# A change to a kernel

A Trainium2 kernel in Tile. Each change is traced through the code before it is run; then its result is given, and at the end why.

## The inputs

From the reference program:

~~~python
D_MODEL = 1024
BATCH = 1
SEQ = 1024
DEPTH = 1
HEAD_DIM = 64
HEADS_PER_GROUP = 8
DILATED_GROUPS = ((128, 1), (512, 4), (2048, 16))
N_GROUPS = len(DILATED_GROUPS)
N_ATTN_HEADS = N_GROUPS * HEADS_PER_GROUP
ATTN_W = N_ATTN_HEADS * HEAD_DIM
ATTN_OUT_W = HEADS_PER_GROUP * HEAD_DIM
BLOCK = 128
REL_BUCKETS = 32
REL_MAX_DISTANCE = 2048
CONV_CHANNELS = D_MODEL
CONV_WIDTH = 31
FFN_HIDDEN = -(-8 * D_MODEL // (3 * 256)) * 256
IN_W = 3 * ATTN_W + 2 * CONV_CHANNELS + 2 * D_MODEL
RMS_EPS = 1e-6
LN_EPS = 1e-5
NEG_INF = -1e30
kernel_name = "hybrid_dilated_attn_conformer_conv_gated_block"
_drawn_inputs = setup_inputs
def setup_inputs(seed: int = 0) -> dict:
    key = jax.random.key(seed)
    ks = jax.random.split(key, 20)
    f32 = jnp.float32
    def nrm(k, shape, scale):
        return jax.random.normal(k, shape, f32) * scale
    def gain(k, shape):
        return 1.0 + 0.05 * jax.random.normal(k, shape, f32)
    return {
        "x": jax.random.normal(ks[0], (BATCH, SEQ, D_MODEL), f32),
        "rel_bias_table": nrm(ks[1], (REL_BUCKETS, N_ATTN_HEADS), 0.2),
        "g_pre_mix": gain(ks[2], (DEPTH, D_MODEL)),
        "w_in": nrm(ks[3], (DEPTH, D_MODEL, IN_W), D_MODEL ** -0.5),
        "b_glu": nrm(ks[4], (DEPTH, 2 * CONV_CHANNELS), 0.02),
        "w_dw": nrm(ks[5], (DEPTH, CONV_WIDTH, CONV_CHANNELS), CONV_WIDTH ** -0.5),
        "b_dw": nrm(ks[6], (DEPTH, CONV_CHANNELS), 0.02),
        "g_conv_ln": gain(ks[7], (DEPTH, CONV_CHANNELS)),
        "b_conv_ln": nrm(ks[8], (DEPTH, CONV_CHANNELS), 0.02),
        "w_conv_out": nrm(ks[9], (DEPTH, CONV_CHANNELS, D_MODEL), CONV_CHANNELS ** -0.5),
        "b_conv_out": nrm(ks[10], (DEPTH, D_MODEL), 0.02),
        "w_attn_out": nrm(ks[11], (DEPTH, ATTN_OUT_W, D_MODEL), ATTN_OUT_W ** -0.5),
        "w_mix_out": nrm(ks[12], (DEPTH, D_MODEL, D_MODEL), D_MODEL ** -0.5),
        "g_post_mix": gain(ks[13], (DEPTH, D_MODEL)),
        "g_pre_ffn": gain(ks[14], (DEPTH, D_MODEL)),
        "w_ffn_in": nrm(ks[15], (DEPTH, D_MODEL, 2 * FFN_HIDDEN), D_MODEL ** -0.5),
        "w_ffn_out": nrm(ks[16], (DEPTH, FFN_HIDDEN, D_MODEL), FFN_HIDDEN ** -0.5),
        "g_post_ffn": gain(ks[17], (DEPTH, D_MODEL)),
    }
def setup_inputs(seed=0):
    import zlib
    import numpy as np
    out = dict(_drawn_inputs(seed))
    spreads = {}
    factors = {'b_glu': 3.046, 'b_conv_ln': 3.637}
    for name, (base, spread) in spreads.items():
        noise = np.random.default_rng([zlib.crc32(name.encode()), seed]).standard_normal(out[name].shape)
        drawn = base * np.exp(spread * noise) if base else spread * noise
        out[name] = __import__('jax').numpy.asarray(drawn.astype(out[name].dtype))
    for name, factor in factors.items():
        out[name] = (out[name] * factor).astype(out[name].dtype)
    return out
~~~

## The kernel

This version passes the check below. Parts that the changes do not touch are left out, as marked.

~~~python
from contextlib import ExitStack
from collections import deque
import math
import concourse.bass as bass
import concourse.tile as tile
from concourse import mybir
from concourse._compat import with_exitstack
F32 = mybir.dt.float32
F32R = mybir.dt.float32r
F16 = mybir.dt.float16
BF16 = mybir.dt.bfloat16
I32 = mybir.dt.int32
AF = mybir.ActivationFunctionType
OP = mybir.AluOpType
AX = mybir.AxisListType
T = 1024
D = 1024
KT = 8
H = 512
FF = 2816
FT = FF // 128
# ... lines 22 to 26 left out
ROOT = 1 / 32
# ... lines 28 to 31 left out
TINY, W_TOP, H_TOP, A_TOP = 2.0 ** -60, 2.0 ** -13, 256.0, 2.0 ** -13
# ... lines 33 to 36 left out
PLAIN = 2
# ... lines 38 to 45 left out
def f(ap):
    return ap if ap.dtype == F16 else ap.bitcast(F32)
class Build:
    def __init__(self, ctx, tc, aps):
        self.tc, self.nc = tc, tc.nc
        self.__dict__.update(aps)
        self.small = ctx.enter_context(tc.tile_pool(name="small", bufs=1))
# ... lines 53 to 59 left out
        self.jobs, self.sent, self.queued = [], 0, 0
        self.f16, self.pre, self.planned, self.scale, self.peak = set(), set(), set(), {}, {}
        self.wsplit = self.nc.vector
    def slot(self, dt=F32, shape=None):
        self.uid += 1
        return self.pool.tile(shape or [128, 1024], dt, tag="b", bufs=NSLOT, name=f"b{self.uid}")
# ... lines 66 to 68 left out
    def half(self, dt=F32, shape=None):
        self.uid += 1
        return self.pool.tile(shape or [128, 512], dt, tag="c", bufs=NHALF, name=f"c{self.uid}")
# ... lines 72 to 79 left out
    def bank(self, tag="g"):
        self.uid += 1
        return self.psum.tile([128, 512], F32, tag=tag, bufs=self.tags[tag], name=f"p{self.uid}")
    def tiny(self, n, tag, bufs, dt=F32):
        self.uid += 1
        return self.small.tile([128, n], dt, tag=tag, bufs=bufs, name=f"{tag}{self.uid}")
    def power(self, dst, src):
        self.nc.vector.tensor_scalar(dst.bitcast(I32), src.bitcast(I32), 0x7F800000, None, op0=OP.bitwise_and)
    def peaks(self, i):
        nc = self.nc
        m = self.tiny(2, "pk", 4)
# ... lines 91 to 97 stand in the diff
        if n == 2:
            self.nc.scalar.activation(p, m[:, 0:1], AF.Identity, bias=m[:, 1:2])
        else:
            self.nc.scalar.copy(p, m[:, 0:1])
        return p
    def bound(self, a, p):
        nc = self.nc
        ps = self.bank(self.stag)
        nc.tensor.matmul(ps[:, 0:1], self.ones16, p, start=True, stop=True)
# ... lines 107 to 112 stand in the diff
        a, w, u = t[:, 0:1], t[:, 1:2], t[:, 2:5]
        self.bound(a, self.peak.pop(i))
        nc.vector.reciprocal(w, a)
        nc.vector.tensor_scalar(u, self.unscale[i >= self.fi0], a, None, op0=OP.mult)
# ... lines 117 to 122 stand in the diff
    def input_scales(self):
        nc = self.nc
# ... lines 125 to 139 stand in the diff
            g = self.small.tile([128, 8], F32, name=f"hg{e}")
            nc.vector.tensor_scalar(g, self.col8(c), t[:, 1:2], None, op0=OP.mult)
            self.gain.append(g)
            self.unscale.append(t[:, 2:5])
            self.top.append(t[:, 1:2])
    def early_scales(self, groups):
        nc = self.nc
        m = self.small.tile([128, 24], F32, name="em")
        t = self.small.tile([128, 5], F32, name="cs")
        self.conv_bias = self.small.tile([128, 8], F32, name="cb")
        for c, x, k in ((0, C_GLN, 32), (1, C_BLN, 1)):
            nc.scalar.activation(self.junk[:, :8], self.col8(x), AF.Square, scale=k * A_TOP, accum_out=m[:, c:c + 1])
        pa = self.total(m[:, 0:2], 2)
        yield 6
        self.bound(t[:, 0:1], pa)
        nc.vector.reciprocal(t[:, 1:2], t[:, 0:1])
        yield 2
        todo = [(e, j) for e, jobs in enumerate(groups) for j in jobs]
        x, ends = None, {len(jobs) + 2 + sum(len(y) for y in groups[:e]): e for e, jobs in enumerate(groups)}
        for n in range(2, len(todo) + 3):
            if x is not None:
                nc.scalar.activation(self.junk, x, AF.Square, scale=W_TOP, accum_out=m[:, n - 1:n])
            x = None
            if n < len(todo) + 2:
                x = self.slot()
                nc.sync.dma_start(x, self.jobs[todo[n - 2][1]][0])
            yield 3
            if n in ends:
                jobs = groups[ends[n]]
                r = self.tiny(1, "er", 2)
                nc.vector.tensor_reduce(r, m[:, n - len(jobs):n], AX.X, OP.add)
                yield 1
                p = self.total(r, 1)
                yield 6
                u = self.small.tile([128, 5], F32, name=f"es{ends[n]}")
                self.bound(u[:, 0:1], p)
                nc.vector.reciprocal(u[:, 1:2], u[:, 0:1])
                nc.vector.tensor_scalar(u[:, 2:5], self.unscale[0], u[:, 0:1], None, op0=OP.mult)
                for j in jobs:
# ... lines 179 to 183 left out
        nc.vector.tensor_scalar(self.conv_bias, self.col8(C_BCO), t[:, 1:2], w, op0=OP.mult, op1=OP.mult)
        nc.vector.tensor_scalar(self.vun, self.scale[groups[0][0]][1], 1 / (KEEP * P_TOP), None, op0=OP.mult)
        self.act_scale, self.conv_un = t[:, 1:2], t[:, 4:5]
    stag = "s"
    def col8(self, c):
        return self.par[:, c:c + 8]
    def bg(self, g):
        e = [g, 0]
        self.gens.append(e)
        return e
    ticks, conv_sums = 0, False
    def later(self, n, step):
        self.plan.setdefault(self.ticks + n, []).append(step)
    def tick(self):
        self.ticks += 1
        for step in self.plan.pop(self.ticks, ()):
# ... lines 200 to 202 left out
        for e in list(self.gens):
            if e[1] > 0:
                e[1] -= 1
                continue
# ... lines 207 to 211 left out
    def beat(self):
        if self.fine is None:
            return
        self.credit += self.RATE
        while self.credit >= 1 and self.fine is not None:
            self.credit -= 1
            if next(self.fine, self) is self:
                self.fine = None
    T, sums = None, None
    def first_sums(self, e):
        while self.T is None:
# ... lines 223 to 235 left out
    def load_ahead(self, i):
        while self.sent < min(len(self.jobs), i + 1):
            j = self.sent
            src, n, kind = self.jobs[j]
            self.raw[j] = self.ring() if kind == "row1" else self.slot()
            self.nc.sync.dma_start(self.raw[j][:, :n], src)
            self.sent += 1
    def part(self, i, c):
        nc = self.nc
        n = self.jobs[i][1]
# ... lines 246 to 250 left out
        if i in self.f16:
            self.scaled_parts(hi[:, s], lo[:, s], r[:, s], self.scale[i][0])
# ... lines 253 to 260 left out
    def scaled_parts(self, hi, lo, x, w):
        self.nc.scalar.activation(hi, x, AF.Copy, scale=w)
        self.nc.vector.scalar_tensor_tensor(lo, x, w, hi, op0=OP.mult, op1=OP.subtract)
# ... lines 264 to 272 left out
    def quarters(self, i, c):
# ... lines 274 to 279 left out
        half = i in self.f16
        sw = None if not half or i in self.pre else self.scale[i][0]
# ... lines 282 to 327 left out
    def weights(self, i):
# ... lines 329 to 340 left out
        return self.hl.pop(i)
    def ready(self, jobs, load, peaks, scales, parts):
        i = jobs[-1]
        if load is not None:
            self.later(load, lambda: self.load_ahead(i))
        if i not in self.f16:
            self.later(parts[0], lambda: self.queue_split(i))
            return
        self.planned.update(jobs)
        if i not in self.early:
            self.later(peaks, lambda: self.peaks(i))
            self.later(scales, lambda: self.scales(i))
        if self.jobs[i][2] == "row2":
            todo = [lambda c=c: self.prescale(i, c) for c in range(2 if i in self.pre else 0)]
            todo += [lambda c=c: self.quarters(i, c) for c in range(3)]
        else:
            todo = [lambda j=j, c=c: self.part(j, c) for j in jobs for c in range(2)]
        for k, x in zip(parts, todo, strict=True):
            self.later(k, x)
    def timed(self, now, then, after):
# ... lines 361 to 364 left out
        if after:
            self.later(14, lambda: self.load_ahead(after[-1]))
        return [self.hl.pop(i) for i in now]
    def pair(self, i):
        J = self.jobs
# ... lines 370 to 374 left out
        if n < len(J) and J[n][2] == "row1":
# ... lines 376 to 380 left out
            todo += [(k, lambda c=c: self.quarters(n + 1, c)) for c, k in enumerate(PC)]
            if self.conv_sums:
                todo.append((22, self.channel_sum))
            self.queued = n + 2
        elif n < len(J):
            self.ready((n, n + 1), 2, 9, 18, (20, 22, 24, 26))
            self.later(16, lambda: self.load_ahead(n + 3))
        for k, s in todo:
            self.plan.setdefault(t + k, []).append(s)
        return self.hl[i]
    def unit(self, w, rhs, nk):
        nc = self.nc
        ps = self.bank()
        hi, lo = w
        for kt in range(nk):
# ... lines 396 to 408 left out
        for kt in range(4):
# ... lines 410 to 415 left out
    def winograd(self, W, T, f11, f12, f21, f22):
        nc = self.nc
        X, Z = self.bank(), self.bank()
        x1, x2, v1 = self.half(), self.half(), self.half()
        self.prod(X, W["A11"], T["B11"], True, False)
        nc.scalar.copy(x1, X)
        self.prod(Z, W["A12"], T["B21"], True, True)
        rest = f11(Z, x1)
        Z = x1 = None
        self.prod(X, W["S2"], T["T2"], False, False)
        nc.scalar.copy(x2, X)
        V = self.bank()
# ... lines 428 to 435 left out
        self.prod(X, W["S3"], T["T3"], False, False)
        rest = f22(X, v1)
        v1 = None
        self.prod(V, W["S4"], T["B22"], False, True)
        if rest:
            rest()
        rest = f12(V, x2)
        V = x2 = None
        self.prod(X, W["A22"], T["T4"], False, True)
# ... lines 445 to 456 stand in the diff
            t1 = self.half()
            nc.vector.tensor_tensor(t1, b11, b12, op=OP.subtract)
            nc.vector.scalar_tensor_tensor(b11, t1, -1.0, b22, op0=OP.mult, op1=OP.subtract)
            keep("T1", t1)
            yield 1
            keep("T2", b11)
            yield 3
# ... lines 464 to 469 stand in the diff
            keep("T3", b22)
            yield 1
            keep("T4", b21)
            yield 0
    def rstd(self, acc, n, eps_col, gap=3):
        nc = self.nc
        nt = n // 128
        ps = self.bank("s")
# ... lines 478 to 480 left out
        st = self.tiny(8, "st", 2)
        rs = self.tiny(8, "rs", 2)
        nc.scalar.activation(st[:, :nt], ps[:, :nt], AF.Sqrt, bias=eps_col)
        nc.vector.reciprocal(rs[:, :nt], st[:, :nt])
# ... lines 485 to 490 left out
        for b in range(0, nt, 4):
            pb = self.bank("s")
            for t in range(b, min(nt, b + 4)):
                nc.tensor.transpose(pb[:, (t - b) * 128:(t - b + 1) * 128],
                                    rs[:, t:t + 1].to_broadcast([128, 128]), self.ident)
            out.append(pb)
        return out
    def consts(self):
        nc = self.nc
        self.ident = self.small.tile([128, 128], F32, name="ident")
        nc.gpsimd.dma_start(self.ident, self.p_ident)
        tab = self.small.tile([33, 24], F32, name="tab")
# ... lines 503 to 505 left out
        self.mean_col = self.small.tile([128, 1], F32, name="mean_col")
        nc.vector.memset(self.mean_col, 1.0 / D)
        self.junk = self.small.tile([128, 1024], BF16, name="junk")
        self.ones16 = self.small.tile([128, 128], BF16, name="ones16")
        nc.vector.memset(self.ones16, 1.0)
        self.eps_rms = self.small.tile([128, 1], F32, name="eps_rms")
        nc.vector.memset(self.eps_rms, RMS_EPS)
        self.eps_ln = self.small.tile([128, 1], F32, name="eps_ln")
        nc.vector.memset(self.eps_ln, LN_EPS)
        warm = self.tiny(1, "warm", 1)
        nc.scalar.activation(warm, self.eps_ln, AF.Square)
    def col(self, c):
        return self.par[:, c:c + 1]
    def bias_lines(self):
# ... lines 520 to 527 left out
        for g in range(3):
            oh, nxt = nxt, load(g + 1) if g < 2 else None
            ps = self.bank()
# ... lines 531 to 540 left out
            self.rep.append(rep)
            yield 14
    def bias_tile(self, g, hp):
        nc = self.nc
        bt = self.tiny(512, "bt", 2)
# ... lines 546 to 551 left out
    def start(self, jobs):
        nc = self.nc
        n = len(jobs)
        xs = [self.slot() for _ in range(KT)]
        for i in jobs:
            self.raw[i] = self.slot()
        self.sent = self.queued = jobs[-1] + 1
        self.gains = self.small.tile([128, 8], F32, name="gains")
        nc.scalar.dma_start(self.gains, self.p_par[:, C_PRE:C_PRE + 8])
        w = [(self.raw[i], self.jobs[i][0]) for i in jobs]
# ... lines 562 to 571 left out
        for kt in range(2, KT):
            nc.sync.dma_start(xs[kt], self.xT[kt])
        self.par = self.small.tile([128, NPAR], F32, name="par")
        nc.gpsimd.dma_start(self.par, self.p_par)
        banks = [[self.bank() for _ in range(2)] for _ in range(n)]
        W = [(self.slot(F32R), self.slot(F32R)) for _ in range(n)]
        self.hH, self.hL, acc = [], [], None
        def weight_parts(i, kt):
            s = slice(kt * 128, (kt + 2) * 128)
            wh, wl = W[i]
            nc.scalar.copy(wh[:, s], self.raw[jobs[i]][:, s])
            nc.vector.tensor_tensor(wl[:, s], self.raw[jobs[i]][:, s], f(wh[:, s]), op=OP.subtract)
# ... lines 584 to 590 left out
        for kt in range(KT):
# ... lines 592 to 613 left out
        for kt in range(KT):
# ... lines 615 to 632 left out
        for hf in range(2):
# ... lines 634 to 640 left out
        for kt in range(KT + 1):
# ... lines 642 to 656 left out
    def gate_out(self, j, sg, hf, ps, raw, un=1.0):
# ... lines 658 to 662 left out
        nc.scalar.activation(s, ps, AF.Sigmoid, bias=self.col(C_BG + j), scale=un)
    def glu_out(self, j, sg, hf, ps, raw, un=None):
# ... lines 665 to 680 left out
        for hf in range(2):
# ... lines 682 to 686 left out
        for hf in range(2):
# ... lines 688 to 705 left out
    def conv(self):
# ... lines 707 to 718 left out
        nxt, src = fetch(0), None
        yield 0
        for b in range(8):
# ... lines 722 to 726 left out
            src = src or phases(nxt)
# ... lines 728 to 748 left out
            src = ahead
# ... lines 750 to 777 left out
    def glu_pair(self, j, job):
# ... lines 779 to 781 left out
        sw, un, neg, _ = self.scale[job]
# ... lines 783 to 915 left out
    def values(self, g, hp):
        x = self.slot(F16, [128, 2 * T])
        d = x.rearrange("p (u e) -> p u e", u=8)
        src = self.d_v[g, hp]
# ... lines 920 to 963 left out
    def attention(self):
        live, s, total = {}, 0, 96
# ... lines 966 to 1014 left out
    def att_s(self, a, p, V, u):
        nc = self.nc
        g, hp, ops, bt, st = p
        if g == 0:
            blocks = [u - 1, u] if u else [u]
        elif g == 1:
            blocks = [u - 1, u] if u % 2 else [u]
        else:
            blocks = [u]
        n = 128 * len(blocks)
        q, k = slice(u * 128, (u + 1) * 128), slice(blocks[0] * 128, blocks[0] * 128 + n)
        ps = self.bank("s")
# ... lines 1027 to 1046 left out
    def tokens_out(self, g, dst, src):
# ... lines 1048 to 1050 left out
        else:
            d = dst.rearrange("(b p c) e -> b p c e", b=2, c=4)
            for b in range(2):
                self.nc.gpsimd.dma_start(d[b], src[:, b::2, :])
    def att_t(self, a):
        nc = self.nc
        nb = len(a["blocks"])
        ps = self.bank("t")
        for hh in range(2):
            for kb in range(nb):
                i = hh * nb + kb
                nc.tensor.transpose(ps[:, i * 128:(i + 1) * 128],
                                    a["sp"][:, hh * 256 + kb * 128:hh * 256 + (kb + 1) * 128], self.ident)
# ... lines 1064 to 1069 left out
    def att_l(self, a):
        hi, lo = a["pt"]
        ps = a.pop("ps")
        n = 2 * len(a["blocks"]) * 128
        self.nc.vector.scalar_tensor_tensor(lo[:, :n], ps[:, :n], P_TOP, hi[:, :n], op0=OP.mult, op1=OP.subtract)
    def att_p(self, a):
        nc = self.nc
        g, hp, u, nb = a["g"], a["hp"], a["u"], len(a["blocks"])
        if u % 4 == 0:
            self.ob = self.bank("o")
        ps = self.ob
        hi, lo = a["pt"]
        for hh in range(2):
            y = ps[:, u % 4 * 128 + hh * 64:u % 4 * 128 + hh * 64 + 64]
            for i, kb in enumerate(a["blocks"]):
# ... lines 1085 to 1096 left out
        if u == 7:
            if g < 2:
                self.tokens_out(g, self.d_att[g, hp], self.O.rearrange("p (u e) -> p u e", u=8))
            else:
                self.merges.append(self.bg(self.merge(hp, a["p"][4], self.O)))
            self.O = None
    def merge(self, hp, st, last):
# ... lines 1104 to 1110 left out
        t = self.tiny(96, "mrg", 2)
# ... lines 1112 to 1114 left out
        nc.vector.tensor_reduce(m, low.rearrange("p g u e -> p u e g"), AX.X, OP.min)
        nc.vector.tensor_tensor(w, low, m.unsqueeze(1).to_broadcast([128, 3, 8, 2]), op=OP.subtract)
# ... lines 1117 to 1119 left out
        nc.vector.tensor_reduce(m, tot.rearrange("p g u e -> p u e g"), AX.X, OP.add)
        nc.vector.reciprocal(r, m)
        x = t[:, 16:32]
        nc.vector.tensor_scalar(x, x, self.vun, None, op0=OP.mult)
        nc.vector.tensor_tensor(w, w, r.unsqueeze(1).to_broadcast([128, 3, 8, 2]), op=OP.mult)
        for g in range(3):
            y = O[g].rearrange("p (u h c) -> p u h c", u=8, h=2)
            a = w[:, g].unsqueeze(3).to_broadcast([128, 8, 2, 64])
# ... lines 1128 to 1139 left out
        for h in range(2):
            ps = self.bank("t")
            for i in range(4):
                u = h * 4 + i
                nc.tensor.transpose(ps[:, i * 128:(i + 1) * 128], O[0][:, u * 128:(u + 1) * 128], self.ident)
# ... lines 1145 to 1147 left out
            if hp > 1:
                nc.vector.tensor_tensor(lo.rearrange("p (m u) -> p u m", u=8)[:, h * 4:h * 4 + 4], y, f(a),
                                        op=OP.subtract)
# ... lines 1151 to 1161 left out
            self.OT[hp] = self.both(x)
            x = None
    spare = None
    def packed(self):
        if self.spare is None:
            x = self.slot(F16, [128, 2 * T])
            self.spare = x[:, T:]
# ... lines 1169 to 1179 stand in the diff
    def conv_norm(self):
        nc = self.nc
        ones = self.ones
        mean = self.slot()
        A = []
        def load():
            A.append(self.slot())
# ... lines 1187 to 1190 left out
        for hf in range(2):
            s = slice(hf * H, (hf + 1) * H)
            ps = self.bank("s")
# ... lines 1194 to 1198 left out
        for b in range(10):
            if b < 4:
                load()
            if b < 8:
                nc.vector.tensor_tensor(A[b], A[b], mean, op=OP.subtract)
            if 0 < b < 9:
                q.append(self.slot())
                nc.scalar.activation(q[-1], A[b - 1], AF.Square)
            if b > 2:
                p = q.pop(0)
# ... lines 1209 to 1213 left out
        pb = yield from self.rstd(q[0], T, self.eps_ln, 8)
        rs = self.slot()
        for hf in range(2):
# ... lines 1217 to 1219 left out
        for b in range(9):
            if b < 8:
                nc.vector.tensor_tensor(A[b], A[b], rs, op=OP.mult)
            if b:
# ... lines 1224 to 1227 left out
                act.append(o)
# ... lines 1229 to 1233 left out
        for b in range(8):
            o = act.pop(0)
            hi, lo = self.two(T)
            for hf in range(2):
                s = slice(hf * H, (hf + 1) * H)
                self.scaled_parts(hi[:, s], lo[:, s], o[:, s], self.act_scale)
                yield 3
            self.cop.append((hi, lo))
            o = None
    def rstd_rows(self, m, e):
        nc = self.nc
        v = self.tiny(4, "rr", 4)
# ... lines 1246 to 1248 left out
        nc.vector.reciprocal(r, t)
# ... lines 1250 to 1253 left out
    def residual(self, banks, x, gain, out, gap=0):
        nc = self.nc
        ss = self.tiny(4, "ss", 4)
        for nh in range(2):
            nc.scalar.activation(out[:, nh * H:(nh + 1) * H], banks[nh], AF.Square, scale=ROOT, accum_out=ss[:, nh:nh + 1])
# ... lines 1259 to 1262 left out
        for nh in range(2):
            s = slice(nh * H, (nh + 1) * H)
            nc.vector.scalar_tensor_tensor(out[:, s], banks[nh], r, gain[:, s], op0=OP.mult, op1=OP.mult)
# ... lines 1266 to 1270 left out
    def mix_norm(self, tt, banks, x):
        nc = self.nc
        x2 = self.ring()
        yield from self.residual(banks, x, self.g_mix, x2)
# ... lines 1275 to 1277 left out
        ss = self.tiny(4, "ss", 4)
        nc.scalar.activation(hn, x2, AF.Square, scale=ROOT, accum_out=ss[:, 0:1])
        r = self.rstd_rows(ss[:, 0:1], self.eps_rms)
        nc.scalar.activation(hn, x2, AF.Copy, scale=r)
        self.hn[tt // 4].append(hn)
        if tt % 4 == 3:
            yield 8
            op, y = [], None
            for kt in range(8):
                ps = self.bank("s")
                for i in range(4):
                    nc.tensor.transpose(ps[:, i * 128:(i + 1) * 128], self.hn[tt // 4][i][:, kt * 128:(kt + 1) * 128], self.ident)
                if y is not None:
                    op.append(self.split(y, H, F16))
# ... lines 1292 to 1304 left out
def build(ctx, tc, aps):
    B = Build(ctx, tc, aps)
# ... lines 1307 to 1309 left out
    def job(src, n=1024, kind=""):
# ... lines 1311 to 1331 left out
    B.fi0 = fi[0][0]
    B.f16 = {*range(glu_jobs[3][0], ao[0]), *range(B.fi0, len(J))}
    B.early = [i for p in vj.values() for i in p] + co
    B.pre = {*range(glu_pairs[0] - 1, min(vj[0, 0]))}
    B.d_conv = [B.dram.tile([128, 1024], F32, name=f"dconv{b}") for b in range(8)]
    B.d_ga = [B.dram.tile([128, 1024], F32, name=f"dga{b}") for b in range(8)]
    B.d_u = [B.dram.tile([128, 1024], F32, name=f"du{b}") for b in range(8)]
    B.d_qk = {(g, hp): [B.dram.tile([256, 1024], F16, name=f"d{n}{g}{hp}") for n in "kq"]
              for g in range(3) for hp in range(4)}
    B.d_gc = [B.dram.tile([128, 1024], F32, name=f"dgc{b}") for b in range(8)]
    B.d_x2 = [B.dram.tile([128, 1024], F32, name=f"dx2{t}") for t in range(8)]
    B.d_q = {n: [B.dram.tile([128, H], F32, name=f"dq{n}_{p}") for p in range(FT // 2)]
             for n in ("A11", "A12", "A22", "S1", "S2", "S3", "S4")}
    B.d_att = {(g, hp): B.dram.tile([T, 128], F32, name=f"datt{g}{hp}") for g in range(2) for hp in range(4)}
    B.d_v = {(g, hp): B.dram.tile([T, 256], F16, name=f"dv{g}{hp}") for g in range(3) for hp in range(4)}
    B.d_ot = [B.dram.tile([128, 1024], F32, name=f"dot{p}") for p in range(2)]
    B.d_st = {(g, hp): B.dram.tile([T, 4], F32, name=f"dst{g}{hp}") for g in range(2) for hp in range(4)}
    def u_out(j, x):
        nc.sync.dma_start(B.d_u[j], x)
        B.un = j + 1
    B.vn, B.un = 0, 0
    j0 = (glu_jobs[0][0], glu_jobs[0][1], glu_jobs[1][0])
    B.banks(g=6, s=2)
    banks = B.start(j0)
    sgs = [B.slot(), B.slot()]
    for hf in range(2):
        B.gate_out(0, sgs[0], hf, banks[0][hf], True)
    for hf in range(2):
        B.glu_out(0, sgs[0], hf, banks[1][hf], True)
    u_out(0, sgs[0])
    for hf in range(2):
        B.gate_out(1, sgs[1], hf, banks[2][hf], True)
    banks = None
    B.stag = "g"
    B.banks(g=5, cv=3)
# ... lines 1367 to 1372 left out
    B.hH, B.hL = B.new
    xs = [[x[:, hf * H:(hf + 1) * H] for x in B.xs] for hf in range(2)]
    B.new = B.xs = B.rs = None
    h = [[(x[:, hf * H:(hf + 1) * H], y[:, hf * H:(hf + 1) * H]) for x, y in zip(B.hH, B.hL)] for hf in range(2)]
    qs = B.bg(B.quarter_sums(xs, (h[0][:4], h[0][4:], h[1][4:]), F16))
# ... lines 1378 to 1389 left out
        for hf in range(2):
# ... lines 1391 to 1404 left out
        B.wsplit = nc.gpsimd
        B.conv_sums = True
        B.bg(conv)
    B.summed = beside
    B.PIECE = 4
# ... lines 1410 to 1415 left out
    B.CONV = (1, 1, 1, 0, 1)
# ... lines 1417 to 1420 left out
    B.T = None
    B.wsplit = nc.vector
    B.PIECE = 4
    for _ in conv:
        pass
    B.gens = [e for e in B.gens if e[0] is not conv]
    B.conv_sums = False
    while B.to_sum:
        B.channel_sum()
    assert bl not in B.gens and es not in B.gens
    B.banks(g=2, s=2, t=2, o=2)
    B.bank("s")
    B.stag = "s"
    B.OT, B.merges = {}, []
# ... lines 1435 to 1437 left out
    for i, (g, hg) in enumerate(vj):
# ... lines 1439 to 1442 left out
        elif i == 4:
            assert cn not in B.gens
            B.later(20, lambda: B.load_ahead(co[0]))
    B.RATE = RU
    B.PIECE = 3
    for n in range(LATE):
        plain_gate(8 - LATE - EARLY + n, late[n], False)
    B.hH = B.hL = None
# ... lines 1451 to 1456 left out
    ws = {}
    for n, hf in [(0, 0), (1, 0), (0, 1), (1, 1)] + [(n, hf) for n in range(2, 8) for hf in range(2)]:
        if hf == 0:
            ws[n] = B.weights(co[n])
            mg[n] = nxt
            nxt = gate_load(B.d_gc[n + 1]) if n < 7 else (gate_load(B.d_ga[0]), gate_load(B.d_gc[0]))
        if B.tags["g"] == 2 and B.fine is None and not any(e in B.gens for e in B.merges):
            B.banks(g=6, s=2)
        if n == 4 and hf == 0:
            op = B.bg(B.out_parts())
        s = slice(hf * H, (hf + 1) * H)
        ps = B.unit(ws[n], lambda kt: tuple(x[:, s] for x in B.cop[kt]), KT)
# ... lines 1469 to 1472 left out
        if hf:
            B.later(9, lambda n=n: nc.sync.dma_start(B.d_gc[n], mg.pop(n)))
            c = None
            del ws[n]
    B.finish(op)
    B.cop = None
    assert B.fine is None
# ... lines 1480 to 1482 left out
        B.banks(g=6, s=2)
    mop = [[None] * 8, [None] * 8]
    rest = lambda: None
    B.PIECE = 1
    B.wsplit = nc.gpsimd
    for n in range(8):
        B.ahead = int(n >= 5)
        w = B.weights(ao[n])
        (c, y), nxt = nxt, (gate_load(B.d_ga[n + 1]), gate_load(B.d_gc[n + 1])) if n < 7 else None
        for hf in range(2):
# ... lines 1493 to 1500 left out
            rest = lambda x=x, c=c[:, s]: nc.vector.tensor_tensor(x[:, H:], c, f(x[:, :H]), op=OP.subtract)
    y = None
    rest()
    B.OT = None
    W = [B.weights(mx[0])]
    B.g_mix = B.row_gain(aps["g_mix_row"])
    B.stag = "s"
    B.hn, B.h2, B.h2f = [[], []], [None, None], [[], []]
    norms = []
    def load_x(tt):
        x = (B.half(), B.half())
        for nh in range(2):
            nc.sync.dma_start(x[nh], aps["x"][tt * 128:(tt + 1) * 128, nh * H:(nh + 1) * H])
        return x
    B.PIECE = 2
    xt = {0: load_x(0), 1: load_x(1)}
    singles = [i for p in fi[:PLAIN] for i in p]
    B.later(1, lambda: B.load_ahead(mx[-1]))
    for e, i in enumerate(singles):
        B.ready((i,), 6 + e, 17 + 2 * e, 35 + 6 * e, (84 + 6 * e, 87 + 6 * e))
    for tiles in ((0, 1), (2,), (3,), (4,), (5,), (6,), (7,)):
        banks = {tt: (B.bank(), B.bank()) for tt in tiles}
        for kt in range(KT):
            if len(W) == kt:
                B.ahead = int(kt < KT - 2)
                W.append(B.weights(mx[kt]))
            for tt in tiles:
                m = mop[tt // 4]
                o = (tt % 4) * 128
                for st, wt, a, b in ((m[kt][:, o:o + 128], W[kt][0], 1, 0), (m[kt][:, o:o + 128], W[kt][1], 0, 0),
                                     (m[kt][:, H + o:H + o + 128], W[kt][0], 0, 1)):
                    for nh in range(2):
                        nc.tensor.matmul(banks[tt][nh], st, wt[:, nh * H:(nh + 1) * H], start=bool(kt == 0 and a),
                                         stop=bool(kt == KT - 1 and b))
# ... lines 1535 to 1538 left out
        B.PIECE = 3
        m = None
        for tt in tiles:
            if tt % 4 == 3:
                mop[tt // 4] = None
            if tt < 6:
                xt[tt + 2] = load_x(tt + 2)
            for e in norms[:-1]:
                B.finish(e)
            norms.append(B.bg(B.mix_norm(tt, banks[tt], xt.pop(tt))))
    for e in norms[:-1]:
# ... lines 1550 to 1555 stand in the diff
        sub = nc.vector.tensor_tensor
        if a12 is None and a22 is None:
            s3 = B.half()
            sub(s3, a11, a21, op=OP.subtract)
            spill(p, "A11", a11)
            spill(p, "S3", s3)
        elif a12 is None:
# ... lines 1563 to 1565 left out
            sub(a11, a21, a11, op=OP.subtract)
            spill(p, "S2", a11)
        else:
            spill(p, "A12", a12)
            s4 = B.half()
            sub(s4, a12, a11, op=OP.subtract)
            spill(p, "S4", s4)
    def ffn_half(j, hf, W):
        o = B.half()
        ps = B.unit(W[0], B.rhs(B.h2[hf]), KT)
        nc.scalar.activation(o, ps, AF.Silu, scale=B.scale[fi[j][0]][1])
        ps = B.unit(W[1], B.rhs(B.h2[hf]), KT)
        nc.vector.scalar_tensor_tensor(o, ps, B.scale[fi[j][1]][1], o, op0=OP.mult, op1=OP.mult)
        held[j, hf] = o
    B.wsplit = nc.vector
    Ws, i = [], fi[PLAIN][1]
    B.ready((i - 1, i), 1, 12, 22, (24, 26, 30))
    B.later(46, lambda: B.load_ahead(i + 2))
    B.later(58, lambda: B.peaks(i + 2))
    for j in range(PLAIN):
        Ws.append((B.weights(fi[j][0]), B.weights(fi[j][1])))
        ffn_half(j, 0, Ws[j])
# ... lines 1588 to 1594 stand in the diff
        Ws[j] = None
    B.summed = lambda: None
# ... lines 1597 to 1603 stand in the diff
                sums(p, q[0], None, q[1], q[3])
                q[1] = q[3] = None
# ... lines 1606 to 1613 stand in the diff
    Wo, al, ws, T2, T3 = {}, {}, {}, {}, {}
    L, R = slice(0, H), slice(H, T)
    def w_load(p, r, c):
        if (p, r) not in Wo:
            Wo[p, r] = B.slot()
        s = (L, R)[c]
        nc.sync.dma_start(Wo[p, r][:, s], wo[2 * p + r][:, s])
    def a_load(k):
        if k < 7 * NP:
            x = B.half()
            nc.sync.dma_start(x, B.d_q[ORDER[k // NP][0]][k % NP])
            al[k] = x
    extra = [(p, 0, 1) for p in range(NP)] + [(p, 1, 1) for p in range(NP)]
    def loads(k):
# ... lines 1628 to 1630 left out
        while extra and (22 - len(extra)) * 30 <= 22 * (k - LEAD + 1):
            w_load(*extra.pop(0))
# ... lines 1633 to 1636 left out
    def splits(k):
        if k >= 7 * NP:
            return
        sub = nc.vector.tensor_tensor
        i, p = divmod(k, NP)
        name = ORDER[i][1]
        x = {"B11": (0, L), "T1": (0, L), "B21": (1, L), "B22": (1, R)}.get(name)
# ... lines 1644 to 1651 stand in the diff
        elif name == "T1":
            sub(t2(p), Wo[p, 1][:, L], t2(p), op=OP.subtract)
        elif name == "B22":
            x = Wo.pop((p, 0))
            sub(x[:, R], Wo.pop((p, 1))[:, R], x[:, R], op=OP.subtract)
            T3[p] = x[:, R]
        elif name == "T3":
            del T3[p]
        elif name == "T4" and p % 2:
            T2[p // 2] = None
    LEAD, AHEAD = 5, 3
    def first():
        yield 14
# ... lines 1665 to 1672 stand in the diff
            nc.vector.tensor_tensor(x, z, x, op=OP.add)
            s[0] = x
            return lambda: nc.scalar.activation(x, x, AF.Silu, scale=un)
        def f22(x, v):
            nc.vector.tensor_tensor(v, x, v, op=OP.add)
            s[1] = v
        def f12(z, x):
            nc.vector.tensor_tensor(x, z, x, op=OP.add)
# ... lines 1681 to 1686 stand in the diff
                    held[1] = x
# ... lines 1688 to 1693 stand in the diff
            else:
                held[0] = s[0]
# ... lines 1696 to 1707 stand in the diff
    C = [[B.slot() for _ in range(4)], []]
# ... lines 1709 to 1715 stand in the diff
        x2 = X2[h * 4 + t]
        square(h, t, c, src)
        o = C[h][t]
        nc.vector.tensor_tensor(o[:, s], src, gain[:, s], op=OP.mult)
        yield gap
        r = B.rstd_rows(SS[h][t][:, c:c + 1], SS[h][t][:, 2:3])
        yield gap
        for s in (L, R):
            nc.vector.scalar_tensor_tensor(o[:, s], o[:, s], r, x2[:, s], op0=OP.mult, op1=OP.add)
            nc.sync.dma_start(aps["out"][(h * 4 + t) * 128:(h * 4 + t + 1) * 128, s], o[:, s])
            yield gap
        C[h][t] = X2[h * 4 + t] = None
    X2, bg = {}, []
# ... lines 1729 to 1731 left out
    def snap(dst, banks):
        for t in range(4):
            nc.scalar.copy(dst[t], banks[t])
    def left0():
        for t in range(4):
# ... lines 1737 to 1740 left out
            nc.vector.tensor_scalar(SS[0][t][:, 2:3], SS[0][t][:, 0:1], RMS_EPS, None, op0=OP.add)
            nc.vector.tensor_tensor(o, o, gain[:, L], op=OP.mult)
            yield 2
    def right1():
        for t in range(4):
            c = C[1][t][:, R]
            square(1, t, 1, c)
            nc.vector.tensor_tensor(c, c, gain[:, R], op=OP.mult)
            nc.vector.tensor_scalar(SS[1][t][:, 2:3], SS[1][t][:, 1:2], RMS_EPS, None, op0=OP.add)
            yield 2
    def half0():
        for t in range(4):
# ... lines 1753 to 1755 left out
            yield from out_norm(0, t, (1, c), 1)
    X, Y = [B.bank("x") for _ in range(4)], None
    for i in range(7):
        if i == 1 or i == 3:
            Y = [B.bank("y") for _ in range(4)]
        acc = Y if i in (1, 3, 4) else X
        outer = i == 6
        def mm(t, k, first, last):
            a, w = al[k], ws[k]
# ... lines 1765 to 1769 left out
        for p in range(n):
            k = i * NP + p
            loads(k + LEAD)
            for t in range(4):
                mm(t, k, p == 0 and i in (0, 1, 3), p == NP - 1)
                if t == 0:
                    splits(k + AHEAD)
# ... lines 1777 to 1782 stand in the diff
            snap([c[:, R] for c in C[0]], X)
        elif i == 3:
            C[1] = [B.slot() for _ in range(4)]
            snap([c[:, R] for c in C[1]], Y)
            for t in range(4):
                x2_load(t)
        elif i == 4:
            bg.append(B.bg(half0()))
        elif i == 5:
            for t in range(4):
                x2_load(4 + t)
                c = C[1][t][:, R]
                nc.vector.tensor_tensor(c, X[t], c, op=OP.add)
            bg.append(B.bg(right1()))
    for t in range(4):
# ... lines 1798 to 1802 left out
        bg.append(B.bg(out_norm(1, t, (0, X[t]), 0)))
    al.clear()
    ws.clear()
    while any(e in B.gens for e in bg):
        B.tick()
    B.pctx.close()
    assert not B.gens, B.gens
    assert B.sent == len(J) and not B.pieces and not B.hl
# ... lines 1811 to 1816 left out
def kernel(**inputs):
    import numpy as np
    import concourse.bacc as bacc
    from concourse.bass_utils import run_bass_kernel_spmd
# ... lines 1821 to 1826 left out
    cols = np.concatenate([w_in[:, 0:3072], w_in[:, 4608:8704]], axis=1)
# ... lines 1828 to 1831 left out
    bg = g["b_glu"][0]
    par = np.concatenate([pc(g["g_pre_mix"][0]), pc(bg[:1024]), pc(bg[1024:]), dw, pc(g["b_dw"][0]),
                          pc(g["g_conv_ln"][0]), pc(g["b_conv_ln"][0]), pc(g["b_conv_out"][0]),
                          pc(g["g_post_mix"][0]), pc(g["g_pre_ffn"][0]), pc(g["g_post_ffn"][0])], axis=1)
    assert par.shape == (128, NPAR)
    off = 255 - np.arange(384)
    onehot = np.zeros((3, 33, 384), np.float32)
    for i, dil in enumerate(DILS):
# ... lines 1840 to 1845 left out
    arrays = {
        "xT": A(g["x"][0].T).reshape(8, 128, 1024),
        "w_in": tiles(cols, 8),
# ... lines 1849 to 1856 left out
        "w_fo": A(g["w_ffn_out"][0]).reshape(FT, 128, 1024),
# ... lines 1858 to 1863 left out
    aps = {n: nc.dram_tensor(n, a.shape, mybir.dt.from_np(a.dtype), kind="ExternalInput").ap()
           for n, a in arrays.items()}
    aps["out"] = nc.dram_tensor("out", (1024, 1024), F32, kind="ExternalOutput").ap()
    with tile.TileContext(nc) as tc:
        with_exitstack(build)(tc, aps)
    r = run_bass_kernel_spmd(nc, [arrays], core_ids=[0])
    return r.results[0]["out"][None]
~~~

## The check

Each version is built for the chip and then run in the instruction-level simulator with its race detector on. The run must end, and the outputs must be finite and agree with the reference within bounds. A version can fail by a data race, a semaphore race, a deadlock, NaN or inf, wrong values, a read of memory that it has not written, or a refusal by the build. The simulator fills memory that was never written with NaN and refuses most reads of bytes that still belong to an earlier tile. Tile gives a tile its slot at its first write; tiles of one tag take their slots in the order in which the code first writes them, while other ready work may be reordered; a deadlock over slots is found when the kernel is built.

## Change 1, to the kernel above

~~~diff
--- before.py
+++ after.py
@@ -91,7 +91,12 @@
         kind = self.jobs[i][2]
         raws = [self.raw[i - 1], self.raw[i]] if kind in ("row2", "second") else [self.raw[i]]
         for c, r in enumerate(raws):
-            nc.scalar.activation(self.junk, r, AF.Square, scale=W_TOP, accum_out=m[:, c:c + 1])
+            q = self.junk
+            if i == len(self.jobs) - 1:
+                q = self.half(BF16, [128, T])
+                self.squares.append(q)
+            nc.scalar.activation(q, r, AF.Square, scale=W_TOP, accum_out=m[:, c:c + 1])
+        q = None
         self.peak[i] = self.total(m, len(raws))
     def total(self, m, n):
         p = self.tiny(1, "pb", 4, BF16)
@@ -107,6 +112,20 @@
         nc.vector.tensor_scalar(a.bitcast(I32), ps[:, 0:1].bitcast(I32), 1, 0x7F800000,
                                 op0=OP.logical_shift_right, op1=OP.bitwise_and)
         nc.vector.tensor_scalar(a, a, 2.0 ** 64, TINY, op0=OP.mult, op1=OP.max)
+    def root(self, a, m):
+        nc = self.nc
+        ps = self.bank(self.stag)
+        nc.tensor.transpose(ps[:, :128], m.to_broadcast([128, 128]), self.ident)
+        nc.vector.tensor_reduce(a, ps[:, :128], AX.X, OP.max)
+        nc.vector.tensor_scalar(a.bitcast(I32), a.bitcast(I32), 1, 0x7F800000,
+                                op0=OP.logical_shift_right, op1=OP.bitwise_and)
+        nc.vector.tensor_scalar(a, a, 2.0 ** 64, TINY, op0=OP.mult, op1=OP.max)
+    def largest(self, k, c):
+        nc = self.nc
+        q, m = self.tiny(8, "pq", 2), self.tiny(1, "pm", 2)
+        nc.scalar.activation(q, self.col8(c), AF.Square, scale=k)
+        nc.vector.tensor_reduce(m, q, AX.X, OP.max)
+        return m
     def scales(self, i):
         nc = self.nc
         t = self.tiny(5, "sc", 8)
@@ -117,6 +136,19 @@
         self.scale[i] = w, t[:, 2:3], t[:, 3:4], t[:, 4:5]
         if self.jobs[i][2] == "second":
             self.scale[i - 1] = self.scale[i]
+    squares = []
+    def last_bound(self, dst):
+        nc = self.nc
+        ps = self.bank(self.stag)
+        for c, q in enumerate(self.squares):
+            for kt in range(KT):
+                nc.tensor.matmul(ps[:, c:c + 1], q[:, kt * 128:(kt + 1) * 128], self.ones16[:, 0:1],
+                                 start=kt == 0, stop=kt == KT - 1)
+        self.squares.clear()
+        v = self.tiny(2, "lb", 1)
+        a = self.unscale[1][:, 0:1]
+        nc.vector.tensor_scalar(v, ps[:, 0:2], a, a, op0=OP.mult, op1=OP.mult)
+        nc.vector.scalar_tensor_tensor(dst, v[:, 0:1], 2.0 ** 80, v[:, 1:2], op0=OP.mult, op1=OP.mult)
     def prescale(self, i, c):
         r = self.raw[i - 1 + c]
         self.nc.scalar.activation(r, r, AF.Copy, scale=self.scale[i][0])
@@ -125,15 +157,13 @@
         self.gain, self.unscale, self.top = [], [], []
         p = []
         for c in (C_PRE, C_PREF):
-            m = self.tiny(2, "pk", 4)
-            nc.scalar.activation(self.junk[:, :8], self.col8(c), AF.Square, scale=1 / H_TOP, accum_out=m[:, 0:1])
-            p.append(self.total(m, 1))
+            p.append(self.largest(1 / H_TOP, c))
         yield 6
         for e, c in enumerate((C_PRE, C_PREF)):
             if e:
                 yield 12
             t = self.small.tile([128, 5], F32, name=f"hs{e}")
-            self.bound(t[:, 0:1], p[e])
+            self.root(t[:, 0:1], p[e])
             nc.vector.reciprocal(t[:, 1:2], t[:, 0:1])
             for k, x in enumerate((1.0, -1.0, 0.125)):
                 nc.vector.tensor_scalar(t[:, 2 + k:3 + k], t[:, 0:1], x, None, op0=OP.mult)
@@ -445,12 +475,12 @@
         if rest:
             rest()
         f21(X)
-    def quarter_sums(self, B, blocks, dt=F32R):
+    def quarter_sums(self, B, blocks, dt=F32R, by=None):
         nc = self.nc
         T = {n: [] for n in ("T1", "T2", "T3", "T4")}
         T["B11"], T["B21"], T["B22"] = blocks
-        def keep(name, x):
-            x = self.split(x, H, dt)
+        def keep(name, x, by=None):
+            x = self.split(x, H, dt, None, by)
             T[name].append((x[:, :H], x[:, H:]))
         for i in range(4):
             b11, b12, b22 = B[0][i], B[1][i], B[1][i + 4]
@@ -464,6 +494,15 @@
         self.T = T
         for i in range(4):
             b11, b12, b21, b22 = B[0][i], B[1][i], B[0][i + 4], B[1][i + 4]
+            if by:
+                by.tensor_tensor(b22, b22, b12, op=OP.subtract)
+                nc.vector.scalar_tensor_tensor(b21, b11, -1.0, b21, op0=OP.mult, op1=OP.subtract)
+                yield 1
+                keep("T4", b21)
+                yield 0
+                keep("T3", b22, by)
+                yield 0
+                continue
             self.wsplit.tensor_tensor(b22, b22, b12, op=OP.subtract)
             nc.vector.scalar_tensor_tensor(b21, b11, -1.0, b21, op0=OP.mult, op1=OP.subtract)
             yield 0
@@ -1169,11 +1208,14 @@
             return x[:, :T]
         x, self.spare = self.spare, None
         return x
-    def split(self, src, n, dt=F32R):
+    def split(self, src, n, dt=F32R, w=None, by=None):
         nc = self.nc
         s = self.packed() if dt == F16 else self.slot(dt)
+        if w is not None:
+            self.scaled_parts(s[:, :n], s[:, 512:512 + n], src, w)
+            return s
         nc.scalar.copy(s[:, :n], src)
-        nc.vector.tensor_tensor(s[:, 512:512 + n], src, f(s[:, :n]), op=OP.subtract)
+        (by or nc.vector).tensor_tensor(s[:, 512:512 + n], src, f(s[:, :n]), op=OP.subtract)
         return s
     def rhs(self, ops):
         return lambda kt: (ops[kt][:, :512], ops[kt][:, 512:])
@@ -1550,6 +1592,32 @@
         B.finish(e)
     B.PIECE = 4
     held = {}
+    sq = B.small.tile([128, 2 * FT - 1], F32, name="sq")
+    sw = B.small.tile([128, FT], F32, name="sw")
+    fs = B.small.tile([128, 8], F32, name="fs")
+    a_top, a_scale, w_top, w_scale, f_un, f_root = (fs[:, i:i + 1] for i in range(6))
+    def measure(n, x):
+        nc.scalar.activation(B.junk[:, :H], x, AF.Square, scale=W_TOP, accum_out=sq[:, n:n + 1])
+    def w_square(n):
+        x = B.slot()
+        nc.sync.dma_start(x, aps["w_fo"][n])
+        B.later(14, lambda: nc.scalar.activation(B.junk, x, AF.Square, scale=W_TOP, accum_out=sw[:, n:n + 1]))
+    def power_of(dst, inv, cols):
+        nc.vector.tensor_reduce(dst, cols, AX.X, OP.max)
+        yield 2
+        B.root(dst, dst)
+        yield 0
+        nc.vector.reciprocal(inv, dst)
+    def activation_power():
+        yield 5
+        yield from power_of(a_top, a_scale, sq)
+        nc.vector.tensor_tensor(f_un, a_top, w_top, op=OP.mult)
+        nc.vector.tensor_scalar(f_root, f_un, ROOT, None, op0=OP.mult)
+    def weight_power():
+        yield 9
+        B.last_bound(sq[:, 0:1])
+        yield 1
+        yield from power_of(w_top, w_scale, sw)
     def spill(p, name, x):
         nc.sync.dma_start(B.d_q[name][p], x)
     def sums(p, a11, a12, a21, a22):
@@ -1588,7 +1656,7 @@
     B.finish(norms[-1])
     B.g_mix = None
     h2 = [[(x[:, :H], x[:, H:]) for x in y] for y in B.h2]
-    qs = B.bg(B.quarter_sums(B.h2f, (h2[0][:4], h2[0][4:], h2[1][4:]), F16))
+    qs = B.bg(B.quarter_sums(B.h2f, (h2[0][:4], h2[0][4:], h2[1][4:]), F16, nc.gpsimd))
     h2 = None
     for j in range(PLAIN):
         ffn_half(j, 1, Ws[j])
@@ -1597,7 +1665,7 @@
     B.first_sums(qs)
     B.h2 = B.h2f = None
     for j in range(0, PLAIN, 2):
-        def plain_sums(n, p=j // 2, q=[held.pop((j + e, hf)) for e in range(2) for hf in range(2)]):
+        def plain_sums(n, p=j // 2, q=[held[j + e, hf] for e in range(2) for hf in range(2)]):
             if n == 0:
                 sums(p, q[0], None, q[1], None)
             elif n == 1:
@@ -1606,8 +1674,12 @@
             else:
                 sums(p, q[0], q[2], None, None)
                 q.clear()
+        for n, x in enumerate([held[j + e, hf] for e in range(2) for hf in range(2)]):
+            B.later((10, 11, 12, 15)[n], lambda n=2 * j + n + 1, x=x: measure(n, x))
+        x = None
         for n in range(3):
             B.later(30 + 5 * n + j, lambda n=n, f=plain_sums: f(n))
+        held.clear()
     NP = FT // 2
     ORDER = (("A11", "B11"), ("A12", "B21"), ("S2", "T2"), ("S1", "T1"), ("S4", "B22"), ("S3", "T3"), ("A22", "T4"))
     wo = aps["w_fo"]
@@ -1644,8 +1716,8 @@
         x = Wo[p, x[0]][:, x[1]] if x else T3[p] if name == "T3" else t2(p)
         if name == "T2":
             sub(x, Wo[p, 1][:, R], Wo[p, 0][:, L], op=OP.subtract)
-        al[k] = B.split(al[k], H)
-        ws[k] = B.split(x, H)
+        al[k] = B.split(al[k], H, F16, a_scale)
+        ws[k] = B.split(x, H, F16, w_scale)
         if name == "B21":
             x = Wo[p, 0]
             sub(x[:, L], x[:, R], x[:, L], op=OP.subtract)
@@ -1665,8 +1737,9 @@
         for k in range(AHEAD):
             splits(k)
             yield 3
+    w_sent, done = 0, None
     for j in range(PLAIN, FT):
-        s = [None, None]
+        s, results = [None, None], []
         un, neg = None, None
         p, odd = divmod(j, 2)
         def f11(z, x):
@@ -1681,6 +1754,7 @@
             def rest():
                 nc.scalar.activation(x, x, AF.Silu, scale=un)
                 nc.vector.scalar_tensor_tensor(x, s[1], neg, x, op0=OP.mult, op1=OP.mult)
+                results.append(x)
                 if odd:
                     sums(p, held[0], None, held[1], x)
                 else:
@@ -1688,6 +1762,7 @@
             return rest
         def f21(x):
             nc.vector.scalar_tensor_tensor(s[0], x, neg, s[0], op0=OP.mult, op1=OP.mult)
+            results.append(s[0])
             if odd:
                 sums(p, held[0], s[0], held[1], None)
                 held.clear()
@@ -1696,12 +1771,25 @@
                 sums(p, held[0], None, held[1], None)
         w = B.pair(fi[j][1])
         un, neg = B.scale[fi[j][1]][1:3]
+        if j > PLAIN:
+            for c, x in enumerate(done):
+                B.later(1 + c, lambda c=c, x=x, n=2 * j - 1: measure(n + c, x))
+            done = x = None
+            for c in range(1 + (j < 8)):
+                if w_sent < FT:
+                    B.later(1 + 4 * c, lambda n=w_sent: w_square(n))
+                    w_sent += 1
+        if j == FT - 2:
+            assert w_sent == FT
+            B.bg(weight_power())
         if j == FT - 1:
+            B.bg(activation_power())
             for k in range(LEAD):
                 loads(k)
             B.bg(first())
         B.winograd(w, B.T, f11, f12, f21, f22)
-        w = None
+        w, done = None, results if j < FT - 1 else None
+        results = None
     B.T = None
     gain = B.row_gain(aps["g_ffn_row"])
     B.banks(x=4, y=4)
@@ -1709,7 +1797,7 @@
     SS = [[B.tiny(4, "so", 8) for _ in range(4)] for _ in range(2)]
     def square(h, t, c, src):
         q = B.half()
-        nc.scalar.activation(q, src, AF.Square, scale=ROOT, accum_out=SS[h][t][:, c:c + 1])
+        nc.scalar.activation(q, src, AF.Square, scale=f_root, accum_out=SS[h][t][:, c:c + 1])
     def out_norm(h, t, last, gap):
         c, src = last
         s = (L, R)[c]
@@ -1777,6 +1865,7 @@
             del al[k], ws[k]
         if i == 0:
             snap([c[:, L] for c in C[0]], X)
+            nc.vector.tensor_scalar(gain, gain, f_un, None, op0=OP.mult)
         elif i == 1:
             bg.append(B.bg(left0()))
         elif i == 2:
~~~

### Trace

1. Hunks in order.
 - `peaks`: for the last job, squares go to BF16 `half` tiles, tag "c", kept in `self.squares`.
 - New `root` (one `stag` bank) and `largest` (tags "pq", "pm").
 - New `last_bound`: one bank, tag "lb", writes `dst`.
 - `input_scales`: gain bound from a maximum instead of a total.
 - `quarter_sums`/`split`: optional engine `by`, optional scale `w`, F16.
 - New tiles `sq` [128,43], `sw` [128,22], `fs` [128,8], with `measure`, `w_square`, `power_of` and two generators.
 - FFN quarter sums move partly to `nc.gpsimd`.
 - `held` is read, its measures are queued, then it is cleared.
 - Output operands become F16 with `a_scale`, `w_scale`.
 - `results`/`done` keep activations for one more job.
 - `square` uses `f_root`; `gain` is multiplied by `f_un`.

2. `root` arithmetic. The transpose of `m.to_broadcast([128, 128])` puts m[j] in column j of every row, so the X max is the maximum over partitions. For biased exponent 127+e, the shift and mask give field (127+e)//2, and 2^64 makes a = 2^((e+1)//2). Thus sqrt(v) < 1.42a. Operands are F32, the same transpose form as in `rstd`; VectorE has one PSUM input. `root(dst, dst)` reads `dst` in the transpose before the reduce writes it, and that order is a tracked dependency.

3. Do the larger input scales overflow F16? Gains are about 1.2 at most: v = 1.4·2^-16, a = 2^-8, so h is scaled by 256, against 8 before. Worst case: |hn| ≤ 32 and |gain| < 1.42·256·a, so |h/a| < 11600. A sum of four terms is under 46400, below 65504. `vun` divides by `KEEP`, whose definition is left out. The norm bound 32·max gain held for the old total as well as for the maximum, but whether `KEEP` was sized to that bound is not printed. This remains a risk, not a finding.

4. Coverage of `sq`. Plain trip j=0: n=0..3 write columns 1..4. At j=3 the two results of j=2 write 5 and 6; at j=12, columns 23 and 24; at j=21, columns 41 and 42. Column 0 comes from `last_bound`. Width is 2·22-1 = 43, so all columns are written. Each `results` list has two entries: `x` in f12's `rest`, and `s[0]` in `f21`. `winograd` calls both before it returns, so `results = None` follows them.

5. Coverage of `sw`. j=3..7 send two each, 10; j=8..19 send one each, 12. `w_sent` is 22 before `assert w_sent == FT` at j=20. The last one starts at tick 1 of j=19 and is squared 14 ticks later, ahead of the reduce in j=20 if a pair lasts that long. The tick sites inside `prod` are left out; `ready` schedules up to tick 30 and beyond for one stage, consistent with enough ticks.

6. Are values measured after in-place sums? `sub(a11, a21, a11)` overwrites an even job's `s[0]`, but in the odd job's `rest`; the measures run at ticks 1 and 2 of that odd job, earlier in trace order. The plain tiles are measured at ticks 10 to 15 and changed at 30 and later. An odd job's a12 is only an input of `s4`. Closed for printed mutations.

7. Is `last_bound` fed? `self.squares` must hold two tiles by about tick 10 of j=20. The code before the loop calls `B.ready` for the first pair, then `load_ahead(i + 2)` at 46 and `peaks(i + 2)` at 58, so peaks run one further pair ahead. Continuing that lead puts peaks of job pair 21 in j=19. The lines in `pair` are left out, so this closes on the printed pattern only.

8. `last_bound` matmuls. lhsT is q[:,128 columns] BF16, rhs `ones16[:, 0:1]`, eight accumulating steps per column. Group c=0 ends before c=1 starts; the Trainium skill (PSUM) says a `first_mm` clears bits and not data, so column 0 survives. Each sum is one output feature's squared norm times 2^-26. Squared norm of h is below 2^10·2^16·2·a² = 2^27·a². Each factor is then 2^53·ps·a², the product 2^106, and W_TOP² = 2^-26 leaves 2^80, the printed constant. `unscale[1][:, 0:1]` is t column 2, which is a. Typical size: ps 2^-26, v 2^-42, dst 2^-4; no underflow or overflow.

9. F16 output operands. Measured row norms bound each element by 2^13·1.42·a. S4 and T4 hold four elements: 46400, within F16. The loose last bound gives `a_scale` near 4; a value near 1 becomes 4, its low part near 2^-9, still well represented. Precision is kept by hi plus lo.

10. Order of scales. `activation_power` starts before `first()`: 5 ticks, reduce over `sq` after ticks 1 and 2, 2 more, root, then reciprocal near tick 10. `first` yields 14 before `splits(0)`. `w_top` and `w_scale` are written in j=20, before `f_un`. `a_scale` therefore has a writer ahead of its first reader.

11. Unscaling. PSUM sums carry 1/(a_top·w_top). `snap` copies and additions are linear. `square` uses ROOT·f_un, so eps is added to a true mean square. `gain` is scaled at i == 0, while `left0` starts at i == 1 and the other uses follow. Each branch is scaled once.

12. GpSimd operands. `by.tensor_tensor` on `b22`, `b12` and the low part touch only SBUF, legal for that engine. T3 and T4 are keyed by name, so swapping them keeps list order. Two F16 splits share one packed slot, an even count.

13. Slots. [128,1024] BF16 is 2048 bytes, equal to [128,512] F32. At the start of j=20: x1, x2, v1, two in `done`, two squares, seven halves. An odd job already needs held two, x1, x2, v1 and a temporary, six. `NHALF` is left out. `held.clear()`, `done = x = None` and `self.squares.clear()` drop references, and packed F16 operands halve the slot use. New small tiles take about 300 bytes of payload.

14. Weighing. No fault follows from the printed lines. The riskiest new access is `last_bound` reading `squares` and PSUM at j=20, closed by the peaks lead in step 7; next are the half count and `KEEP`. The forecast is a pass.

Verdict before the run: it passes the check (chance of passing: 77 in 100).

### Result

The version passed the check. It also gave the right result on a Trainium2 chip.

## Why change 1 passed

A near version read memory that it had not written, or went out of bounds:

~~~text
RuntimeError: Attempt to read data for sbuf tensor sq_11494 (id: 1144) accessed memory that's partially uninitialized
~~~

From that version to this one:

~~~diff
--- before.py
+++ after.py
@@ -1676,5 +1676,5 @@
                 q.clear()
         for n, x in enumerate([held[j + e, hf] for e in range(2) for hf in range(2)]):
-            B.later((10, 11, 12, 15)[n], lambda n=n, x=x: measure(2 * j + n + 1, x))
+            B.later((10, 11, 12, 15)[n], lambda n=2 * j + n + 1, x=x: measure(n, x))
         x = None
         for n in range(3):
~~~

The place most easily broken is the column index of the plain tiles' measures. They are queued in `for j in range(0, PLAIN, 2)`, whose only trip is j=0, but run 10 to 15 ticks later. By then `for j in range(PLAIN, FT)` has rebound the same `j` of `build`, most likely to 2. The default in `lambda n=2 * j + n + 1, x=x: measure(n, x)` computes the column when the step is queued, so columns 1, 2, 3 and 4 are written.

The near version left `2 * j + n + 1` in the lambda's body. With j=2 the four calls write columns 5, 6, 7 and 8. Those columns have other writers later, from trips j=3 and j=4, while columns 1 to 4 have none. The reduce over all of `sq` in `power_of(a_top, a_scale, sq)` then reads them. That fits the message's "partially uninitialized" for `sq_11494`. The message does not name the columns or the reading instruction, so both are likely, inferred from the code.

The other columns have writers in this version: `last_bound` writes 0, and the trips j=3 to j=21 write 5 to 42 through `n=2 * j - 1`, also bound when queued. The deciding rule is Python's late binding of closure variables, seen in the code; the checker's refusal of unwritten bytes comes from the message.

The trace in hindsight. The forecast was right. Step 4 decided it: columns 1 to 4, 5 to 42 and 0 recount to the full 43. It did not name what makes "n=0..3 write columns 1..4" true, the default argument evaluated before `j` is rebound, so the real risk was closed by its count only. Step 13 is false in "New small tiles take about 300 bytes of payload": `sq`, `sw` and `fs` take 292, and tags "pq", "pm" and "lb" add 64, 8 and 8, giving 372. Steps 3, 5, 7 and 13 leaned on left-out lines: `KEEP`, tick sites, the peaks lead and `NHALF`. The pass settles those doubts for this run's inputs: values agree, `squares` was usable and the halves sufficed. It does not prove step 3's bound in general.

To carry over. When a change queues lambdas that run in a later loop, check that every index whose loop variable is rebound before they run is bound when queued, and evaluate an unbound one with the loop variable's value at run time. Then match the columns written against the whole range a later reduce reads.
